# A change to a kernel

A Trainium2 kernel in Tile. Each change is traced through the code before it is run; then its result is given, and at the end why.

## The inputs

From the reference program:

~~~python
D_MODEL = 1024
BATCH = 1
SEQ = 1024
DEPTH = 1
DA_HEADS = 8
DA_HEAD_DIM = 64
DA_V_DIM = 2 * DA_HEAD_DIM
DA_QK_WIDTH = 2 * DA_HEADS * DA_HEAD_DIM
DA_WIDTH = DA_HEADS * DA_V_DIM
GLA_HEADS = 4
GLA_K_DIM = 128
GLA_V_DIM = 256
GLA_QK_WIDTH = GLA_HEADS * GLA_K_DIM
GLA_WIDTH = GLA_HEADS * GLA_V_DIM
GLA_GATE_RANK = 16
GLA_GATE_NORMALIZER = 16.0
GLA_CHUNK = 64
MIX_WIDTH = DA_WIDTH + GLA_WIDTH
Q_BLOCK = 128
NORM_EPS = 1e-6
IN_SPLITS = (DA_QK_WIDTH, DA_QK_WIDTH, DA_WIDTH, DA_WIDTH,
             GLA_QK_WIDTH, GLA_QK_WIDTH, GLA_WIDTH, GLA_WIDTH, GLA_GATE_RANK)
IN_WIDTH = sum(IN_SPLITS)
kernel_name = "hymba_diffattn_gla_sandwich"
_drawn_inputs = setup_inputs
def setup_inputs(seed: int = 0) -> dict:
    key = jax.random.key(seed)
    ks = jax.random.split(key, 14)
    f32 = jnp.float32
    L = DEPTH
    return {
        "x": jax.random.normal(ks[0], (BATCH, SEQ, D_MODEL), f32),
        "pre_norm_g": 1.0 + 0.02 * jax.random.normal(ks[1], (L, D_MODEL), f32),
        "post_norm_g": 1.0 + 0.02 * jax.random.normal(ks[2], (L, D_MODEL), f32),
        "w_in": jax.random.normal(ks[3], (L, D_MODEL, IN_WIDTH), f32) * D_MODEL ** -0.5,
        "w_gk_up": jax.random.normal(ks[4], (L, GLA_GATE_RANK, GLA_QK_WIDTH), f32) * GLA_GATE_RANK ** -0.5,
        "b_gk": 0.01 * jax.random.normal(ks[5], (L, GLA_QK_WIDTH), f32),
        "lambda_q1": 0.1 * jax.random.normal(ks[6], (L, DA_HEAD_DIM), f32),
        "lambda_k1": 0.1 * jax.random.normal(ks[7], (L, DA_HEAD_DIM), f32),
        "lambda_q2": 0.1 * jax.random.normal(ks[8], (L, DA_HEAD_DIM), f32),
        "lambda_k2": 0.1 * jax.random.normal(ks[9], (L, DA_HEAD_DIM), f32),
        "attn_subln_g": 1.0 + 0.02 * jax.random.normal(ks[10], (L, DA_V_DIM), f32),
        "gla_norm_g": 1.0 + 0.02 * jax.random.normal(ks[11], (L, GLA_V_DIM), f32),
        "w_out": jax.random.normal(ks[12], (L, MIX_WIDTH, D_MODEL), f32) * MIX_WIDTH ** -0.5,
    }
def setup_inputs(seed=0):
    import zlib
    import numpy as np
    out = dict(_drawn_inputs(seed))
    spreads = {}
    factors = {'post_norm_g': 3.944,
     'b_gk': 8.0,
     'lambda_q1': 4.685,
     'lambda_k2': 8.0,
     'attn_subln_g': 5.6,
     'gla_norm_g': 5.111}
    for name, (base, spread) in spreads.items():
        noise = np.random.default_rng([zlib.crc32(name.encode()), seed]).standard_normal(out[name].shape)
        drawn = base * np.exp(spread * noise) if base else spread * noise
        out[name] = __import__('jax').numpy.asarray(drawn.astype(out[name].dtype))
    for name, factor in factors.items():
        out[name] = (out[name] * factor).astype(out[name].dtype)
    return out
~~~

## The kernel

This version passes the check below. Parts that the changes do not touch are left out, as marked.

~~~python
from contextlib import ExitStack, nullcontext
import concourse.bass as bass
import concourse.tile as tile
from concourse import mybir
from concourse.masks import make_identity
from concourse._compat import with_exitstack
F32 = mybir.dt.float32
F32R = mybir.dt.float32r
AF = mybir.ActivationFunctionType
ALU = mybir.AluOpType
PSUM = bass.MemoryType.PSUM
P = 128
S = 1024
D = 1024
NT = S // P
KT = D // P
HB = 4
DA_HEADS = 8
GLA_HEADS = 4
EPS = 1e-6
BIG = 1e30
LAM_INIT = 0.2
QA, KA, VA, GA, QB, KB, VB, GB, GKL = 0, 1024, 2048, 3072, 4096, 4608, 5120, 6144, 7168
GK_RANK = 16
QSCALE = 128.0 ** -0.5
# ... lines 26 to 43 left out
):
    nc = tc.nc
    act, dve, pool, pe, sp = nc.scalar, nc.vector, nc.gpsimd, nc.tensor, nc.sync
    def fp(t):
        return t.bitcast(F32)
    def cols(half):
        return slice(half * 512, half * 512 + 512)
    const = ctx.enter_context(tc.tile_pool(name="const", bufs=1))
    pre_g = const.tile([P, KT], F32, name="pre_g")
    ident = const.tile([P, P], F32, name="ident")
    make_identity(nc, ident)
    eps_t = const.tile([P, 1], F32, name="eps_t")
    pool.memset(eps_t, EPS)
    ones = const.tile([P, P], F32R, name="ones")
    pool.memset(fp(ones), 1.0)
    NZ = 512
    maskt = const.tile([P, NZ + P], F32, name="maskt")
# ... lines 61 to 65 left out
    dsteps = [const.tile([P, NT], F32, name=f"dstep{g}") for g in range(GLA_HEADS)]
    bgk = const.tile([P, GLA_HEADS], F32, name="bgk")
    sub_g = const.tile([P, 1], F32, name="sub_g")
    gla_g = const.tile([P, 2], F32, name="gla_g")
    lam = const.tile([P, 1], F32, name="lam")
    lams = const.tile([P, 2], F32, name="lams")
# ... lines 72 to 84 left out
    psum = ctx.enter_context(tc.tile_pool(name="psum", bufs=1, space=PSUM))
    def bank(i, shape, name):
        return psum.tile(shape, F32, tag=f"b{i}", name=name)
    free = list(range(8))
    def take_bank(shape, name):
        i = free.pop(0)
        return bank(i, shape, name), i
    def mm(*a, **k):
        tc.keep_in_program_order(pe.matmul(*a, **k))
    def tr(dst, src):
        tc.keep_in_program_order(pe.transpose(dst, src, ident))
    edge = ctx.enter_context(tc.tile_pool(name="edge", bufs=1, side="right"))
    pool.memset(edge.tile([P, 120], F32, name="edge"), 0.0)
    hw = ctx.enter_context(tc.tile_pool(name="hw", bufs=1, side="right", reuse_waits="tile"))
    hpool_cm = tc.tile_pool(name="hpool", bufs=1, side="right")
    hpool = hpool_cm.__enter__()
    H = {}
    def block(n):
        if n not in H:
            pool_h, pieces = (hpool, 1) if n in ("s3", "s4") else (hw, 2)
            H[n] = [
                [
                    pool_h.tile(
# ... lines 108 to 114 left out
    def at(part, j):
        per = HB // len(part)
        return part[j // per][:, j % per]
    for n in ("h11", "h12"):
        block(n)
    kp = ctx.enter_context(tc.tile_pool(name="kp", bufs=1))
    ap_cm = tc.tile_pool(name="ap", bufs=1)
    ap = ap_cm.__enter__()
    def t2k(tag, bufs, name, dt=F32, shape=(P, 512)):
        return ap.tile(list(shape), dt, tag=tag, name=name, bufs=bufs)
    def t_c(name, dt=F32):
        return t2k("c", 4, name, dt)
    def t_st(name, dt=F32):
        return t2k("st", 4, name, dt)
# ... lines 129 to 133 left out
    for h in (0, 4):
        pairs += [("VA", h, VA + h * P), ("VA", h + 2, VA + h * P + 256)]
        pairs += [(n, h + 2, c + h * P + 256) for n, c in (("KA", KA), ("QA", QA)) if not h]
        pairs += [(n, 4, c + 512) for n, c in (("KA", KA), ("QA", QA)) if h]
    pairs += [("GA", g, GA + g * P) for g in range(0, DA_HEADS, 2)]
    pairs += [("KA", 6, KA + 768), ("QA", 6, QA + 768)]
    def wide(p):
        return pairs[p][0] in ("VA", "VB")
    raws = {}
    def load_raw(p, halves=(0, 1)):
        if p >= len(pairs):
            return
        c0 = pairs[p][2]
        for kh in halves:
            if kh not in raws.setdefault(p, {}):
                r = ap.tile([P, HB, 256], F32, tag="raw", name="w_raw", bufs=4)
                rows = slice(kh * 512, kh * 512 + 512)
                sp.dma_start(r, w_in[0, rows, c0 : c0 + 256].rearrange("(k p) c -> p k c", p=P))
                raws[p][kh] = r
    EARLY = 5
    order = [(0, 1), (1, 1), (0, 2), (1, 2), (2, 1), (3, 1), (2, 2), (3, 2), (4, 1), (4, 2)]
    n_early = len(order)
    y, z = len(pairs) - 2, len(pairs) - 1
    groups = []
    for p in range(y):
        if wide(p) and p % 2:
            groups[-1].append(p)
        else:
            groups.append([p])
    for prev, group in zip([[]] + groups, groups):
        for n in (1, 2, 5, 6, 4, 7):
            if (group[0], n) not in order[:n_early]:
                order += [(p, n) for p in group]
            if n == (7 - len(group) if group[0] < EARLY else 2):
                order += [(p, 3) for p in prev]
    i = order.index((1, 4))
    order[i : i + 2] = order[i + 1], order[i]
    order += [(y, 1), (y, 2), (y - 1, 3), (y, 5), (z, 1), (z, 2), (z, 5), (y, 6), (z, 6), (y, 4)]
    order += [(y, 7), (z, 4), (z, 7), (y, 3), (z, 3)]
    LEAD = 8
    ws, ws_wide, early = {}, {}, {}
    def load_early(p):
        c0 = pairs[p][2]
        if wide(p):
            early[p] = [kp.tile([P, HB, 256], F32, tag=f"ks{i}", name="w_early") for i in range(2)]
        else:
            r = kp.tile([P, 2, HB, P], F32, tag="ks0", name="w_early")
            early[p] = [r[:, 0], r[:, 1]]
        for kh, r in enumerate(early[p]):
            rows = slice(kh * 512, kh * 512 + 512)
            n = 256 if wide(p) else P
            sp.dma_start(r, w_in[0, rows, c0 : c0 + n].rearrange("(k p) c -> p k c", p=P))
    def prepare(i):
        if i >= len(order) or i in ws:
            return
        if i < 4:
            act_ins, dve_ins = normed[0][:2]
            with tc.issue_after(act_ins.ins), tc.issue_after(dve_ins.ins):
                make_weights(i)
        else:
            make_weights(i)
    def fetch_raw(p, n, i):
        if not wide(p):
            load_raw(p)
            if i >= n_early:
                load_raw(p + 1)
        elif p >= 4 or p == 0:
            load_raw(p)
            if p and n == 1:
                load_raw(p + 1)
            if n == 4:
                load_raw(p + 2, (0,))
                if p == 0:
                    load_raw(3, (0,))
            elif n == 7:
                if p == 0:
                    load_raw(3, (1,))
                else:
                    load_raw(p + 2, (1,))
        else:
            if n == 5:
                load_raw(2, (1,))
            elif n == 4:
                load_raw(4, (0,))
            elif n == 7:
                load_raw(4, (1,))
    def make_weights(i):
        p, n = order[i]
        if wide(p) and p % 2:
            ws[i] = ws_wide[p - 1, n]
            return
        if p in early and n < 3:
            src = early[p][n - 1]
        else:
            fetch_raw(p, n, i)
            if wide(p):
                (b11, b21), (b12, b22) = ([raws[q].get(kh) for kh in range(2)] for q in (p, p + 1))
            else:
                top, bot = raws[p][0], raws[p][1]
                b11, b12 = top[:, :, :P], top[:, :, P:]
                b21, b22 = bot[:, :, :P], bot[:, :, P:]
            def sub(dst, a, b):
                dve.tensor_tensor(dst, a, b, ALU.subtract)
                return dst
            if n == 5:
                src = sub(b11, b12, b11)
            elif n == 6:
                src = sub(b11, b22, b11)
            elif n == 4:
                src = sub(b21, b21, b11)
            elif n == 7:
                src = sub(b12, b22, b12)
            else:
                src = {1: b11, 2: b21, 3: b22}[n]
        if wide(p):
            w = [ap.tile([P, HB, 256], F32R, tag="ring", name="w", bufs=NRING) for _ in range(2)]
            ws_wide[p, n] = w
        else:
            w2 = ap.tile([P, 2, HB, P], F32R, tag="ring", name="w", bufs=NRING)
            w = [w2[:, 0], w2[:, 1]]
        act.copy(w[0], src)
        dve.tensor_tensor(w[1], src, fp(w[0]), ALU.subtract)
        ws[i] = w
    LEFT = {1: "h11", 2: "h12", 3: "s4", 4: "h22", 5: "s1", 6: "s2", 7: "s3"}
    NRING = 5
    def multiply(i, ps, start):
        p, n = order[i]
        hi, lo = H[LEFT[n]]
        w = ws.pop(i)
        if not wide(p):
            for j, (a, b) in enumerate(((0, hi), (1, hi), (0, lo))):
                for k in range(HB):
                    mm(
                        ps, w[a][:, k, :], at(b, k),
                        start=(start and j == 0 and k == 0), stop=(j == 2 and k == HB - 1),
                        skip_group_check=not start,
                    )
            return
        for j, (a, b) in enumerate(((0, hi), (1, hi), (0, lo))):
            for k in range(HB):
                for t in range(2):
                    c = (p % 2 * 2 + t) * P
                    mm(
                        ps[:, t * 256 : t * 256 + 256], at(b, k)[:, c : c + P], w[a][:, k, :],
                        start=(start and j == 0 and k == 0 and t == 0),
                        stop=(j == 2 and k == HB - 1), skip_group_check=True,
                    )
    decs = {}
    def take(kind, n, half, unit, c):
        cs = cols(half)
        if kind in ("QA", "KA"):
            h = n + unit
            ending = made[0] > len(order) - LEAD
            if ending and order[made[0] - 1][1] == 7:
                raw = ap.tile([P, 2, 512], F32R, tag="raw", name="qk_st", bufs=4)
                hi, lo = raw[:, 0], raw[:, 1]
            else:
                hi, lo = t_st("qk_hi", F32R), c.bitcast(F32R)
            scale = -0.125 if kind == "QA" else 1.0
            act.activation(hi, c, AF.Copy, scale=scale)
            dve.scalar_tensor_tensor(lo, c, scale, fp(hi), ALU.mult, ALU.subtract)
            d = qk_d["q" if kind == "QA" else "k"][h]
            for t, src in enumerate((hi, lo)):
                for m in range(2):
                    ins = sp.dma_start(d[m, t, :, cs], fp(src)[64 * m : 64 * m + 64])
                    if ending:
                        tc.keep_in_program_order(ins)
        elif kind in ("GA", "GB"):
            g = t_st("g")
            act.activation(g, c, AF.Exp, scale=-1.0)
            act.activation(g, g, AF.Ln, bias=1.0)
            act.activation(g, g, AF.Exp, scale=-1.0)
            dve.tensor_tensor(c, c, g, ALU.mult)
            d = g_d[n + unit] if kind == "GA" else gg_d[n][unit]
            sp.dma_start(d[:, cs], c)
        elif kind == "QB":
            g = n + unit
            e_q, _ = decs[g]
            qd = t_st("gqd")
            dve.scalar_tensor_tensor(c, c, QSCALE, e_q[:, cs], ALU.mult, ALU.mult)
            dve.tensor_tensor(
                qd.rearrange("p (n i) -> p n i", i=P),
                c.rearrange("p (n i) -> p n i", i=P),
                dsteps[g][:, half * 4 : half * 4 + 4].unsqueeze(2).to_broadcast([P, 4, P]),
                ALU.mult,
            )
            for t, src in enumerate((c, qd)):
                sp.dma_start(gq_d[g][t, :, cs], src)
        else:
            g = n + unit
            dve.tensor_tensor(c, c, decs[g][1][:, cs], ALU.mult)
            sp.dma_start(gq_d[g][2, :, cs], c)
    def take_values(p, half, unit, p0, p1):
        kind, n, _ = pairs[p - p % 2]
        tiles = slice(half * 4 + p % 2 * 2, half * 4 + p % 2 * 2 + 2)
        p0, p1 = (t.rearrange("p (n u c) -> p u n c", u=2, c=P) for t in (p0, p1))
        if kind == "VB":
            st = t_st("gv_st").rearrange("p (u n c) -> p u n c", u=2, c=P)
            dve.tensor_tensor(st, p0, p1, ALU.add)
            for u in range(2):
                sp.dma_start(gv_d[n + unit][u, :, tiles, :], st[:, u])
        else:
            c, hi = t_c("c"), t_st("v_hi", F32R)
            c, hi, lo = (
                t.rearrange("p (u n c) -> p u n c", u=2, c=P) for t in (c, hi, c.bitcast(F32R))
            )
            dve.tensor_tensor(c, p0, p1, ALU.add)
            act.copy(hi, c)
            dve.tensor_tensor(lo, c, fp(hi), ALU.subtract)
            for t, src in enumerate((hi, lo)):
                for u in range(2):
                    sp.dma_start(v_d[n + 2 * unit + u][t, :, tiles, :], fp(src[:, u]))
    sums = {}
    def step(i):
        p, n = order[i]
        kind, m, _ = pairs[p]
        def snap(k, ps):
            other = k == "s3" and (wide(p) or p >= len(pairs) - 2)
            b[k] = t_c("s") if other else t2k("s", 4, "s")
            act.copy(b[k], ps)
        b = sums.setdefault(p, {})
        name = {1: "x", 2: "y", 5: "z", 6: "x", 4: "y", 7: "x", 3: "z"}[n]
        if n in (1, 2, 4, 5):
            b[name], b["i" + name] = take_bank([P, 512], name)
        ps = b[name]
        multiply(i, ps, n not in (6, 7, 3))
        def done(half, unit, p0, p1):
            if wide(p):
                return take_values(p, half, unit, p0, p1)
            c = t_c("c")
            dve.tensor_tensor(c, p0, p1, ALU.add)
            take(kind, m, half, unit, c)
        if n == 1:
            snap("s1", ps)
        elif n == 2:
            done(0, 0, ps, b["s1"])
            free.append(b["iy"])
        elif n == 6:
            snap("s2", ps)
        elif n == 7:
            snap("s3", ps)
            free.append(b["ix"])
            done(1, 1, b["z"], b["s3"])
            done(1, 0, b["y"], b["s3"])
            free.append(b["iy"])
        elif n == 3:
            done(0, 1, ps, b["s2"])
            free.append(b["iz"])
    dec_n = [0]
    def t_dec(name):
        dec_n[0] += 1
        return kp.tile([P, S], F32, tag=("k0", "k1", "q0", "q1")[dec_n[0] % 4], name=name)
    xs, x2 = [], []
    def load_x(st):
        if st < 4:
            if st % 2 == 0:
                tag = ("s3_hi0", "s3_lo0")[st // 2]
                x2.append(hpool.tile([P, 2, D], F32, tag=tag, name="x2"))
            xt = x2[-1][:, st % 2, :]
        else:
            xt = t_dec("xt")
        sp.dma_start(xt, x[0, st * P : (st + 1) * P, :])
        xs.append(xt)
    def scale_x(st, cs, engine=pool):
        x_cs = xs[st][:, cs]
        return engine.tensor_scalar(x_cs, x_cs, norms[st], 1.0, ALU.mult, ALU.mult)
    norms, normed = {}, []
    def norm_x(*sts):
        n = len(sts)
        ssq = const.tile([P, 4, n], F32, tag=f"ssq{sts[0]}", name="ssq", bufs=1)
        for i, st in enumerate(sts):
            junk = hw.tile([P, D], F32, tag=("s2_hi0", "s2_lo0")[st % 2], name="junk")
            ins = act.activation(
                junk, xs[st], AF.Square, scale=D**-0.5, accum_out=ssq[:, 0, i : i + 1]
            )
            if n == 1:
                tc.keep_in_program_order(ins)
        pin = tc.keep_in_program_order if n == 1 else None
        normed[:] = [rstd(nc, ssq[:, :, :n], ssq[:, 0, :n], eps_t, pin)]
        for i, st in enumerate(sts):
# ... lines 414 to 418 left out
    for st in range(4):
        load_x(st)
    sp.dma_start(pre_g, pre_norm_g[0].rearrange("(k p) -> p k", p=P))
    load_raw(0)
    for st in range(4, 8):
        load_x(st)
    load_raw(1)
    load_early(2)
    load_early(4)
    for st in range(4):
        norm_x(st)
    for st in range(4):
        scale_x(st, cols(1))
    def put(ps, k, dst, j):
        hi, lo = dst
        act.activation(at(hi, j), ps, AF.Copy, scale=pre_g[:, k : k + 1])
        dve.scalar_tensor_tensor(
            at(lo, j), ps, pre_g[:, k : k + 1], fp(at(hi, j)), ALU.mult, ALU.subtract
        )
    f1 = [hpool.tile([P, HB, 512], F32, tag=f"s4_{n}0", name=f"f1{n}") for n in ("hi", "lo")]
    def first(h):
        ps = [take_bank([P, 512], "xT") for _ in range(HB)]
# ... lines 441 to 444 left out
        hi, lo = H[("h11", "h12")[h]]
        for j in range(HB):
            put(ps[j][0], h * HB + j, (hi, lo), j)
            if h:
                act.activation(f1[h][:, j], ps[j][0], AF.Copy, scale=pre_g[:, h * HB + j : h * HB + j + 1])
            else:
                pool.tensor_tensor(f1[h][:, j], fp(at(hi, j)), fp(at(lo, j)), ALU.add)
            free.append(ps[j][1])
    def parts(n, j, f):
        hi, lo = block(n)
        act.copy(at(hi, j), f)
        dve.tensor_tensor(at(lo, j), f, fp(at(hi, j)), ALU.subtract)
    def blocks(j):
        pss = []
        for k in (j, j + HB):
            ps, i = take_bank([P, 512], "xT")
            for n in range(4):
                tr(ps[:, n * P : (n + 1) * P], xs[4 + n][:, k * P : (k + 1) * P])
            pss.append(ps)
            free.append(i)
        k = j + HB
        h21 = t_c("h21")
        act.activation(h21, pss[0], AF.Copy, scale=pre_g[:, j : j + 1])
        put(pss[1], k, block("h22"), j)
        s1 = t_c("s1")
        dve.scalar_tensor_tensor(s1, pss[1], pre_g[:, k : k + 1], h21, ALU.mult, ALU.add)
        parts("s1", j, s1)
        h11 = f1[0][:, j]
        dve.tensor_tensor(h21, h11, h21, ALU.subtract)
        dve.tensor_tensor(h11, s1, h11, ALU.subtract)
        parts("s2", j, h11)
        parts("s3", j, h21)
    made = [0]
    fill = []
    wo_todo = [(e % 16, dh) for e in range(8, 24) for dh in range(2)]
    wo_open = []
    def wo_step(n):
        if n in (1, 6) and wo_open:
            e, dh, raw = wo_open.pop()
            hi = t_c("wo_hi", F32R)
            act.copy(hi, raw)
            lo = raw.bitcast(F32R)
            dve.tensor_tensor(lo, raw, fp(hi), ALU.subtract)
            for t, src in enumerate((hi, lo)):
                sp.dma_start(wod[e][t][:, cols(dh)], fp(src))
        if n in (2, 4) and wo_todo:
            e, dh = wo_todo.pop(0)
            raw = ap.tile([P, 512], F32, tag="t4", name="wo_raw", bufs=1)
            sp.dma_start(raw, w_out[0, e * P : (e + 1) * P, cols(dh)])
            wo_open.append((e, dh, raw))
    def go(n):
        for _ in range(n):
            i = made[0]
            if i == len(order):
                return
            made[0] = i + 1
            for a in range(4):
                prepare(i + a)
            step(i)
            if order[i][0] > EARLY and not (wide(order[i][0]) and order[i][0] % 2):
                wo_step(order[i][1])
            if fill and next(fill[0], 0) == 0:
                fill.pop(0)
    prepare(0)
# ... lines 509 to 521 left out
    s4 = [kp.tile([P, 2, 512], F32, tag=f"k{i}", name="s4") for i in range(2)]
    for j in range(HB):
        dve.tensor_tensor(s4[j // 2][:, j % 2], f1[1][:, j], f1[0][:, j], ALU.subtract)
    for j in range(HB):
        parts("s4", j, s4[j // 2][:, j % 2])
    gkl = kp.tile([P, S], F32R, tag="ks0", name="gkl")
    ku = kp.tile([P, 2, 512], F32R, tag="ks1", name="ku")
    up, keep = ku[:, 0], fp(ku)[:, 1]
    def low_rank():
        R = GK_RANK
# ... lines 532 to 535 left out
        wl2 = kp.tile([P, KT + HB, 64], F32R, tag="q0", name="wl2")
# ... lines 537 to 539 left out
        pool.memset(fp(wl2), 0.0)
        dve.tensor_tensor(wd, wl[:, HB:], wl[:, :HB], ALU.subtract)
        for dst, src in ((wl2[:, :KT], wl), (wl2[:, KT:], wd)):
            dve.tensor_copy(dst[:, :, :R], src)
            dve.tensor_tensor(dst[:, :, 32 : 32 + R], src, fp(dst[:, :, :R]), ALU.subtract)
        pool.memset(fp(gkl), 0.0)
        pool.memset(fp(up), 0.0)
        dve.tensor_copy(up[0:R], gk_up)
        dve.tensor_copy(up[32 : 32 + R], gk_up)
        dve.tensor_tensor(up[64 : 64 + R], gk_up, fp(up[0:R]), ALU.subtract)
        dve.tensor_tensor(up[96 : 96 + R], gk_up, fp(up[0:R]), ALU.subtract)
        go(2)
        for half in range(2):
# ... lines 553 to 555 left out
            for part in range(2):
                for o, n in terms:
                    for k in range(HB):
                        mm(
                            ps[:64], wl2[:, o + k, :], at(H[n][part], k),
                            start=(part == 0 and o == 0 and k == 0),
                            stop=(part == 1 and o != 0 and k == HB - 1),
                        )
            free.append(i)
            low = t_c("low")[:R]
            act.copy(low, ps[32 : 32 + R])
            dve.tensor_tensor(low, low, ps[:R], ALU.add)
            dve.tensor_copy(gkl[0:R, cs], low)
            dve.tensor_copy(gkl[64 : 64 + R, cs], low)
            dve.tensor_tensor(gkl[32 : 32 + R, cs], low, fp(gkl[0:R, cs]), ALU.subtract)
            dve.tensor_tensor(gkl[96 : 96 + R, cs], low, fp(gkl[0:R, cs]), ALU.subtract)
            go(1)
    def decay(g):
        b, t = t_dec("b"), t_dec("t")
        for half in range(2):
# ... lines 576 to 578 left out
            act.activation(t[:, cs], ps, AF.Abs, bias=bgk[:, g : g + 1])
            dve.tensor_scalar(b[:, cs], ps, bgk[:, g : g + 1], 0.0, ALU.add, ALU.min)
            free.append(i)
        act.activation(t, t, AF.Exp, scale=-1.0)
        act.activation(t, t, AF.Ln, bias=1.0)
        dve.tensor_tensor(t, b, t, ALU.subtract)
        for half in range(2):
            cs = cols(half)
            dve.tensor_tensor_scan(b[:, cs], keep, t[:, cs], 0.0, ALU.mult, ALU.add)
        b4 = b.rearrange("p (n c i) -> p n c i", c=2, i=64)
        dstep = dsteps[g]
        last = const.tile([P, NT, 2], F32, tag="last", name="last", bufs=2)
        dve.tensor_copy(last, b4[:, :, :, 63])
        dve.tensor_tensor(
            b4[:, :, 0, :], b4[:, :, 0, :],
            last[:, :, 0:1].to_broadcast([P, NT, 64]), ALU.subtract,
        )
        dve.tensor_copy(dstep[:, 0:1], last[:, 0, 0:1])
        dve.tensor_tensor(dstep[:, 1:], last[:, 1:, 0], last[:, :-1, 1], ALU.add)
        act.activation(dstep, dstep, AF.Exp, scale=1.0 / 16)
        act.activation(t, b, AF.Exp, scale=-1.0 / 16)
        act.activation(b, b, AF.Exp, scale=1.0 / 16)
        decs[g] = b, t
    go(6)
    sp.dma_start(bgk, b_gk[0].rearrange("(t p) -> p t", p=P))
# ... lines 604 to 608 left out
    sp.dma_start(sub_g, attn_subln_g[0].rearrange("(p o) -> p o", o=1))
    dve.tensor_scalar(sub_g, sub_g, 1.0 - LAM_INIT, None, ALU.mult)
    sp.dma_start(gla_g, gla_norm_g[0].rearrange("(t p) -> p t", p=P))
    lam4 = t_c("lam4").rearrange("p (a b) -> p a b", b=128)[:, :, :64]
    for i, src in enumerate((lambda_q1, lambda_k1, lambda_q2, lambda_k2)):
        sp.dma_start(lam4[:, i, :], src[0:1, :].to_broadcast([P, 64]))
    for i in range(2):
        dve.tensor_tensor(lam4[:, 2 * i, :], lam4[:, 2 * i, :], lam4[:, 2 * i + 1, :], ALU.mult)
        dve.tensor_reduce(lams[:, i : i + 1], lam4[:, 2 * i, :], mybir.AxisListType.X, ALU.add)
    act.activation(lams, lams, AF.Exp)
    dve.tensor_tensor(lam, lams[:, 0:1], lams[:, 1:2], ALU.subtract)
    dve.tensor_scalar(lam, lam, LAM_INIT, None, ALU.add)
    go(order.index((8, 2)) - made[0])
    go(2)
    decay(2)
# ... lines 624 to 626 left out
    def gla_loads(g, half):
        if g < GLA_HEADS and (g, half) not in loaded:
            cs = cols(half)
            kq = kp.tile([P, 2, 512], F32, tag="q0", name="kq")
            v = kp.tile([P, 2, 4, P], F32, tag="k0", name="gv")
            qd = kp.tile([P, 512], F32, tag="q1", name="gqd")
# ... lines 633 to 639 left out
    def gla(g):
        u = None
        for half in range(2):
            cs = cols(half)
            kq, v, qd = gla_loads(g, half)
            gates = kp.tile([P, 2, 512], F32, tag="ks1", name="gg")
            yield
            o = kp.tile([P, 2, 512], F32, tag="ks0", name="go")
            an = kp.tile([P, 2, 4, P], F32, tag="k1", name="gan")
            a, kn = an[:, 0], an[:, 1]
            pa, ib = take_bank([P, 4, P], "pa")
            for i in range(4):
                c = slice(i * P, i * P + P)
                mm(pa[:, i, :], kq[:, 0, c], kq[:, 1, c], start=True, stop=True)
            free.append(ib)
            act.copy(a, pa)
            pool.affine_select(
                a, a, [[0, 4], [1, P]], ALU.is_ge, 0.0, base=0, channel_multiplier=-1
            )
            pk, ib = take_bank([P, 4, P], "pk")
            for i in range(4):
                tr(pk[:, i, :], kq[:, 0, i * P : i * P + P])
            free.append(ib)
            act.copy(kn, pk)
            for t in range(2):
                sp.dma_start(gates[:, t], gg_d[g][t, :, cs])
# ... lines 666 to 669 left out
            for m in range(2):
# ... lines 671 to 678 left out
                for i in range(min(2, NT - 1 - n)):
                    u1, u = u, ap.tile([P, 256], F32, tag="gu", name="gu", bufs=5)
                    if u1 is None:
                        dve.tensor_copy(u, kv[:, i])
                    else:
                        dve.scalar_tensor_tensor(
                            u, u1, dsteps[g][:, n + i : n + i + 1], kv[:, i], ALU.mult, ALU.add
                        )
                    us.append(u)
                free.append(ib)
            yield
            yield
            for m in range(2):
                po, ib = take_bank([P, 2, 256], "gpo")
                for i in range(2):
                    c = slice((2 * m + i) * P, (2 * m + i + 1) * P)
                    for t in range(2):
                        oc = po[:, t, i * P : (i + 1) * P]
                        mm(
                            oc, v[:, t, 2 * m + i, :], a[:, 2 * m + i, :],
                            start=True, stop=(us[2 * m + i] is None),
                        )
                        if us[2 * m + i] is not None:
                            u_t = us[2 * m + i][:, t * P : (t + 1) * P]
                            mm(oc, u_t, qd[:, c], start=False, stop=True)
                act.copy(o[:, :, m * 256 : m * 256 + 256], po)
                free.append(ib)
            yield
            gla_loads(*((g, 1) if half == 0 else (g + 1, 0)))
            sqs = kp.tile([P, 2, 512], F32, tag="k1", name="sqs")
            for t in range(2):
                act.activation(sqs[:, t], o[:, t], AF.Square)
            sq = t_c("sq")
            dve.tensor_tensor(sq, sqs[:, 0], sqs[:, 1], ALU.add)
            hl = kp.tile([P, 2, 512], F32R, tag="k1", name="sq_hl")
            act.copy(hl[:, 0], sq)
            dve.tensor_tensor(hl[:, 1], sq, fp(hl[:, 0]), ALU.subtract)
            yield
            yield
# ... lines 718 to 721 left out
            r = t_c("r")
            act.activation(r, ms, AF.Ln, bias=eps_t, scale=1.0 / 256)
            free.append(ib)
            act.activation(r, r, AF.Exp, scale=-0.5)
            m_hi = gates.bitcast(F32R)
            for t in range(2):
                dve.scalar_tensor_tensor(
                    o[:, t], o[:, t], gla_g[:, t : t + 1], r, ALU.mult, ALU.mult
                )
                dve.tensor_tensor(o[:, t], o[:, t], gates[:, t], ALU.mult)
                act.copy(m_hi[:, t], o[:, t])
                m_lo = o[:, t].bitcast(F32R)
                dve.tensor_tensor(m_lo, o[:, t], fp(m_hi[:, t]), ALU.subtract)
                for i, src in enumerate((m_hi[:, t], m_lo)):
                    sp.dma_start(
                        mixe[half * 4 : half * 4 + 4, i, :, 2 * g + t, :].rearrange("s p c -> p s c"),
                        fp(src).rearrange("p (s c) -> p s c", c=P),
                    )
            yield
    def chain(*streams):
        for st in streams:
            yield from st
    def load_qk(h, n, half):
        if h % 2 and half == 0 and n != "q":
            t = smps[0].tile([P, 2, 512], F32R, tag=f"{n}0", name=f"{n}0")
        else:
            t = kp.tile([P, 2, 512], F32R, tag=f"{n}{half}", name=f"{n}{half}")
# ... lines 749 to 757 left out
    qk, smps, qk_load = {}, [], []
    go(order.index((12, 5)) - made[0])
    fill.append(chain(*(gla(g) for g in range(GLA_HEADS))))
    go(len(order) - made[0] - LEAD)
    for _ in fill[0] if fill else ():
        pass
# ... lines 764 to 771 left out
    def weights(e):
        i = e % 8
        wo[e] = [
            hw.tile(
                [P, D], F32R, tag=f"{('h11', 'h12', 's1', 'h22')[i // 2]}_{n}{i % 2}", name=f"wo_{n}"
            )
            for n in ("hi", "lo")
        ]
        for t in range(2):
            ins = sp.dma_start(fp(wo[e][t]), wod[e][t])
            if E + 6 <= e < 2 * E:
                tc.keep_in_program_order(ins)
    n_mix = [0]
    def mix_tiles():
        n_mix[0] += 1
        return [
            hw.tile([P, 8, P], F32R, tag=f"s2_{n}{n_mix[0] % 2}", name=f"m_{n}")
            for n in ("hi", "lo")
        ]
    def mix(st):
        part = mix_tiles()
        for t in range(2):
            ins = sp.dma_start(fp(part[t]), mixe[st, t])
            if st < 2:
                tc.keep_in_program_order(ins)
        return part
# ... lines 798 to 804 left out
    go(3)
    assert not wo_todo and not wo_open
    ap_cm.__exit__(None, None, None)
    hpool_cm.__exit__(None, None, None)
    order_b = list(free)
    assert len(order_b) == 8
    SC, TR, PO, Y = order_b[:3], order_b[3:5], order_b[5], order_b[6:]
    def merge(*streams):
        now = [st[0] for st in streams]
        live = [iter(st[3]) for st in streams]
        until = [None] * len(streams)
        while any(live):
            ready = [i for i, it in enumerate(live) if it and (until[i] is None or until[i]())]
            i = min(ready, key=lambda i: now[i])
            now[i] = max(now[i], min(now[k] for k in ready))
            c = next(live[i], None)
            until[i] = None
            if c is None:
                live[i] = None
            elif callable(c):
                until[i] = c
            else:
                begin, end, cost, _ = streams[i]
                now[i] += c * (end - begin) / cost
    smp_cm = tc.tile_pool(name="sm", bufs=1, reuse_waits="tile")
    smp = smp_cm.__enter__()
    smps.append(smp)
    pp = ctx.enter_context(tc.tile_pool(name="pp", bufs=1, side="right", reuse_waits="tile"))
    stored, last_mix = [], {}
    def pin(first, ins):
        if first:
            tc.keep_in_program_order(ins)
    def parts_of(n):
        return [(0, max(n, 256))] if n <= 512 else [(0, 512), (512, max(n, 768))]
    def load_v(h):
        v = [smp.tile([P, NT, P], F32R, tag="v", name=f"v{t}", bufs=4) for t in range(2)]
        for t in range(2):
            with tc.issue_after(qk_load[0]) if h else nullcontext():
                ins = sp.dma_start(fp(v[t]), v_d[h][t])
            if h == 0:
                tc.keep_in_program_order(ins)
        return v
    v_first = load_v(0)
    n_sc, n_tr = [0], [0]
    def sc_bank(name, shape):
        n_sc[0] += 1
        return bank(SC[n_sc[0] % 3], shape, name)
    def tr_bank(name, shape):
        n_tr[0] += 1
        return bank(TR[n_tr[0] % 2], shape, name)
    w, used, scored, opened = {}, set(), [], {}
    def scores(h, qb):
        n = (qb + 1) * P
        qc = slice(qb % 4 * P, qb % 4 * P + P)
        st = const.tile([P, 6], F32, tag="stt", name="stt", bufs=4)
        p0 = pp.tile([P, n], F32, tag=f"p0_{qb}", name="p0", bufs=1 + (qb > 5))
        p1 = smp.tile([P, S], F32, tag="p1", name="p1", bufs=2)
        for m, p in enumerate((p0, p1)):
            q = qk[h, "q", qb // 4][:, m, qc]
            parts = parts_of(n)
            if h == DA_HEADS - 1 and (qb, m) in ((1, 1), (0, 0), (0, 1)):
                parts = [(0, 512)]
            for i, (a, b) in enumerate(parts):
# ... lines 868 to 877 left out
                e = min(b, n)
                last = i == len(parts) - 1
                behind = tc.issue_after(lowest[0]) if (h, qb) == (0, NT - 2) else nullcontext()
                with behind:
                    ins = dve.tensor_tensor_reduce(
                        p[:, a:e], sc[:, : e - a],
                        maskt[:, NZ + P - (e - a) :] if last else maskt[:, : e - a],
                        1.0, 3e38 if i == 0 else st[:, 4 + m : 5 + m], ALU.add, ALU.min,
                        st[:, m : m + 1] if last else st[:, 4 + m : 5 + m],
                    )
# ... lines 888 to 890 left out
                if last:
                    act.activation(
                        p[:, :n], p[:, :n], AF.Exp, bias=st[:, m : m + 1], scale=-1.0,
                        accum_out=st[:, 2 + m : 3 + m],
                    )
# ... lines 896 to 922 left out
    def blocks_of(kt, half):
        return range(max(kt - 4 * half, 0), 4)
    def turn(h, half, kts):
        pt = tr_bank("wtr", [P, 512])
        n = 0
        for kt in kts:
            for i in blocks_of(kt, half):
                tr(pt[:, n : n + P], w[h, 4 * half + i][:, kt * P : (kt + 1) * P])
                n += P
        hi = smp.tile([P, 512], F32R, tag="wt_hi", name="wt_hi", bufs=3)
        lo = smp.tile([P, 512], F32R, tag="wt_lo", name="wt_lo", bufs=3)
        act.copy(hi[:, :n], pt[:, :n])
        dve.tensor_tensor(lo[:, :n], pt[:, :n], fp(hi[:, :n]), ALU.subtract)
        return hi, lo
    def weigh(po, half, kts, v, wt):
        hi, lo = wt
        n = 0
        for kt in kts:
            ns = len(blocks_of(kt, half)) * P
            for i, (a, b) in enumerate(((v[0], hi), (v[1], hi), (v[0], lo))):
                mm(
                    po[:, 512 - ns :], a[:, kt, :], b[:, n : n + ns],
                    start=(kt == 0 and i == 0), stop=(kt >= 4 * half and i == 2),
                    skip_group_check=True,
                )
            n += ns
    def attn_norm(h, half, o):
        if h < DA_HEADS - 1:
            gate = smp.tile([P, 512], F32, tag="gate", name="gate", bufs=2)
        else:
            gate = kp.tile([P, 512], F32, tag=("q1", "k1")[half], name="gate")
        with tc.issue_after(qk_load[0]):
            sp.dma_start(gate, g_d[h][:, cols(half)])
        sq = smp.tile([P, 512], F32, tag="r", name="sq", bufs=1)
        hl = smp.tile([P, 512], F32R, tag="sq_hl", name="sq_hl", bufs=1)
        fold = smp.tile([P, 512], F32, tag="fold", name="fold", bufs=1)
# ... lines 959 to 972 left out
        r = smp.tile([P, 512], F32, tag="r", name="r", bufs=1)
        act.activation(r, ms, AF.Ln, bias=eps_t, scale=1.0 / P)
        act.activation(r, r, AF.Exp, scale=-0.5)
# ... lines 976 to 984 left out
    def all_values():
        AHEAD = 2
# ... lines 987 to 992 left out
        def norm_step():
            while norms_todo:
                c = next(norms_todo[0], None)
                if c is not None:
                    return
                norms_todo.pop(0)
        for i, (h, half, kts) in enumerate(units):
# ... lines 1000 to 1010 left out
            if kts == (0,):
                o = smp.tile([P, 512], F32, tag="o", name="o", bufs=3)
# ... lines 1013 to 1031 left out
    wop = ctx.enter_context(tc.tile_pool(name="wop", bufs=1, side="right", reuse_waits="tile"))
    mix_load = []
    def load_mix(st, e, n, pool_d=None):
        rows = slice(st * P, (st + 1) * P)
        if pool_d:
            raw = pool_d.tile([P, 4, P], F32, tag="m_raw", name="m_raw", bufs=4)
        else:
            raw = wop.tile([P, 4, P], F32, tag="m_raw", name="m_raw", bufs=4)
        mix_load[:] = [sp.dma_start(raw[:, :n, :], md[:, e : e + n, rows]).ins]
        return raw
    def mix_part(st, e, n, raw=None, pool_d=None):
        raw = load_mix(st, e, n, pool_d) if raw is None else raw
        if pool_d:
            hi, lo = (
                pool_d.tile([P, 4, P], F32R, tag=f"m_{p}", name=f"m_{p}", bufs=4) for p in ("hi", "lo")
            )
        else:
            hi, lo = mix_tiles()
        pin(pool_d, act.copy(hi[:, :n, :], raw[:, :n, :]))
        dve.tensor_tensor(lo[:, :n, :], raw[:, :n, :], fp(hi[:, :n, :]), ALU.subtract)
        return hi, lo
    def last_part(st, part):
        src = last_mix[st // 4][:, st % 4 * P : st % 4 * P + P]
        hi, lo = part
        pin(True, act.copy(hi[:, 3, :], src))
        dve.tensor_tensor(lo[:, 3, :], src, fp(hi[:, 3, :]), ALU.subtract)
    def times(ps, part, e0, dh, e, last):
        mh, ml = part
        hi, lo = wo[e]
        for i, (a, b) in enumerate(((mh, hi), (ml, hi), (mh, lo))):
            mm(
                ps, a[:, e - e0, :], b[:, cols(dh)],
                start=(e == e0 and i == 0), stop=(e == last and i == 2),
            )
    def y_bank(st, dh, name):
        return bank(Y[dh], [P, 512], name)
    def y_tile(ps):
        y = smp.tile([P, 512], F32, tag="yst", name="yst", bufs=2)
        act.copy(y, ps)
        return y
    def out_early():
        part = mix0
        ps = [y_bank(0, dh, "ypart") for dh in range(2)]
# ... lines 1075 to 1083 left out
        for st in range(1, NT - 1):
# ... lines 1085 to 1095 left out
        ps = [y_bank(NT - 1, dh, "ypart") for dh in range(2)]
# ... lines 1097 to 1107 left out
        for n, st in enumerate(ENDS):
# ... lines 1109 to 1126 left out
        for n, st in enumerate(ENDS[:2]):
# ... lines 1128 to 1132 left out
        for st in ENDS[:2]:
# ... lines 1134 to 1141 left out
    def sums_of(n):
        if n not in sums_so_far:
            yp = sums_so_far[n] = kp.tile([P, 2, 512], F32, tag=("k0", "ks0", "q0")[n], name="yp")
            for dh in range(2):
                sp.dma_start(yp[:, dh], yd[ENDS[n]][dh])
        return sums_so_far[n]
    def mix_pair(n):
        hi, lo = (t.rearrange("p (a b) c -> p a b c", b=4) for t in mix_tiles())
        for i, st in enumerate(ENDS[n : n + 2]):
            raw = load_mix(st, 4, 3)
            act.copy(hi[:, i, :3], raw[:, :3])
            dve.tensor_tensor(lo[:, i, :3], raw[:, :3], fp(hi[:, i, :3]), ALU.subtract)
            parts_d[st] = hi[:, i], lo[:, i]
    def early_ends():
        for e in range(4, 7):
            last_times(ENDS[2], 0, parts_d[ENDS[2]], e)
        for st in ENDS[:2]:
            last_part(st, parts_d[st])
            for dh in range(2):
                last_times(st, dh, parts_d[st], 7)
        seed(ENDS[2], 1, PO, sums_of(2)[:, 1])
        for st in ENDS[2:4]:
            last_part(st, parts_d[st])
    parts_d, ps_d = {}, {}
    opened.update(dict.fromkeys(Y))
    LAST, ENDS = 2, [4, 5, 6, 7, 0, 1, 2, 3]
    def open_bank(b):
        if b not in opened:
            opened[b] = bank(b, [P, 512], "yps")
            mm(opened[b], ones, wo[4][0][:, :512], start=True, stop=True)
    def seed(st, dh, b, yp):
        open_bank(b)
        ps = ps_d[st, dh] = opened.pop(b, None) or bank(b, [P, 512], "yps")
        opened[b] = None
        pin(b not in Y, act.copy(ps, yp))
    def last_times(st, dh, part, e):
        mh, ml = part
        hi, lo = wo[e]
        for i, (a, b) in enumerate(((mh, hi), (ml, hi), (mh, lo))):
            mm(
                ps_d[st, dh], a[:, e - 4, :], b[:, cols(dh)],
                start=False, stop=(e == 7 and i == 2), skip_group_check=True,
            )
    T = 8 * 36.0
    LAG, SOON = 34.0, 2.0
# ... lines 1187 to 1196 left out
    fin = ctx.enter_context(tc.tile_pool(name="fin", bufs=3, reuse_waits="tile"))
    post_g = fin.tile([P, D], F32, name="post_g", bufs=1)
# ... lines 1199 to 1201 left out
    def fetch(n):
        if n >= NT:
            return
        st = ENDS[n]
        if n > 3:
            raws_d[n] = load_mix(st, 4, 3, fin)
        if n > 2:
            yps[n] = [fin.tile([P, 512], F32, name="yp", bufs=6) for _ in range(2)]
            for dh in range(2):
                sp.dma_start(yps[n][dh], yd[st][dh])
        if n >= NT - LAST:
            xts[n] = fin.tile([P, D], F32, name="xt", bufs=2)
            sp.dma_start(xts[n], x[0, st * P : st * P + P, :])
    def prime(n):
        if n < 3 or n >= NT:
            return
        st = ENDS[n]
        if n > 3:
            parts_d[st] = mix_part(st, 4, 3, raws_d[n], fin)
            last_part(st, parts_d[st])
        for dh in range(2):
            seed(st, dh, banks[(2 * n + dh) % 8], yps[n][dh])
    def finish(n):
        st = ENDS[n]
        rows = slice(st * P, (st + 1) * P)
        y = fin.tile([P, D], F32, name="y")
        ssq = const.tile([P, 4, 1], F32, tag="end_ssq", name="ssq", bufs=3)
        for dh in range(2):
            for e in range((8, 8, 7 - 3 * dh)[n] if n < 3 else 4, 8):
                last_times(st, dh, parts_d[st], e)
            junk = fin.tile([P, 512], F32, name="junk", bufs=2)
# ... lines 1233 to 1257 left out
    for n in range(NT):
        prime(n + 2)
        fetch(n + 4)
        finish(n)
def rstd(nc, t, s, eps, pin=None):
    pin = pin or (lambda ins: ins)
    pin(nc.scalar.activation(t[:, 1], s, AF.Ln, bias=eps))
    exp = pin(nc.scalar.activation(t[:, 1], t[:, 1], AF.Exp, scale=-0.5))
    half = pin(nc.vector.tensor_scalar(t[:, 2], s, eps, -0.5, ALU.add, ALU.mult))
# ... lines 1267 to 1277 left out
_INS = [
# ... lines 1279 to 1281 left out
_TC = {"schedule_with_timeline_sim": True}
_OUTS = [((1, 1024, 1024), "float32")]
def kernel(**inputs):
# ... lines 1285 to 1291 left out
    for name in _INS:
        a = _np.ascontiguousarray(inputs[name])
        arrays[f"in_{name}_dram"] = a
        args.append(nc.dram_tensor(f"in_{name}_dram", a.shape, _mybir.dt.from_np(a.dtype), kind="ExternalInput").ap())
    for i, (shape, dtype) in enumerate(_OUTS):
        dt = _mybir.dt.from_np(_np.dtype(dtype))
        args.append(nc.dram_tensor(f"out_{i}_dram", shape, dt, kind="ExternalOutput").ap())
# ... lines 1299 to 1304 left out
~~~

## The check

Each version is built for the chip and then run in the instruction-level simulator with its race detector on. The run must end, and the outputs must be finite and agree with the reference within bounds. A version can fail by a data race, a semaphore race, a deadlock, NaN or inf, wrong values, a read of memory that it has not written, or a refusal by the build. The simulator fills memory that was never written with NaN and refuses most reads of bytes that still belong to an earlier tile. Tile gives a tile its slot at its first write; tiles of one tag take their slots in the order in which the code first writes them, while other ready work may be reordered; a deadlock over slots is found when the kernel is built.

## Change 1, to the kernel above

~~~diff
--- before.py
+++ after.py
@@ -160,16 +160,13 @@
             groups[-1].append(p)
         else:
             groups.append([p])
-    for prev, group in zip([[]] + groups, groups):
-        for n in (1, 2, 5, 6, 4, 7):
-            if (group[0], n) not in order[:n_early]:
-                order += [(p, n) for p in group]
-            if n == (7 - len(group) if group[0] < EARLY else 2):
-                order += [(p, 3) for p in prev]
-    i = order.index((1, 4))
-    order[i : i + 2] = order[i + 1], order[i]
-    order += [(y, 1), (y, 2), (y - 1, 3), (y, 5), (z, 1), (z, 2), (z, 5), (y, 6), (z, 6), (y, 4)]
-    order += [(y, 7), (z, 4), (z, 7), (y, 3), (z, 3)]
+    for group, after in zip(groups, groups[1:] + [[]]):
+        for n in (1, 2, 5, 6, 7, 4, 3):
+            order += [(p, n) for p in group if (p, n) not in order]
+            if n == 7 and len(group) == 1 and after:
+                order += [(p, 1) for p in after[:1]]
+    order += [(y, 1), (y, 2), (y, 5), (z, 1), (z, 2), (z, 5), (y, 6), (z, 6), (y, 7)]
+    order += [(z, 7), (y, 4), (z, 4), (y, 3), (z, 3)]
     LEAD = 8
     ws, ws_wide, early = {}, {}, {}
     def load_early(p):
@@ -195,27 +192,25 @@
     def fetch_raw(p, n, i):
         if not wide(p):
             load_raw(p)
-            if i >= n_early:
+            if i >= n_early and n > 1:
                 load_raw(p + 1)
         elif p >= 4 or p == 0:
             load_raw(p)
             if p and n == 1:
                 load_raw(p + 1)
-            if n == 4:
+            if n == 7:
                 load_raw(p + 2, (0,))
+            elif n == 4:
                 if p == 0:
-                    load_raw(3, (0,))
-            elif n == 7:
-                if p == 0:
-                    load_raw(3, (1,))
+                    load_raw(3)
                 else:
                     load_raw(p + 2, (1,))
         else:
             if n == 5:
                 load_raw(2, (1,))
+            elif n == 7:
+                load_raw(4, (0,))
             elif n == 4:
-                load_raw(4, (0,))
-            elif n == 7:
                 load_raw(4, (1,))
     def make_weights(i):
         p, n = order[i]
@@ -279,19 +274,19 @@
                         stop=(j == 2 and k == HB - 1), skip_group_check=True,
                     )
     decs = {}
-    def take(kind, n, half, unit, c):
+    def take(kind, n, half, unit, src, c):
         cs = cols(half)
         if kind in ("QA", "KA"):
             h = n + unit
             ending = made[0] > len(order) - LEAD
-            if ending and order[made[0] - 1][1] == 7:
+            if ending and order[made[0] - 1][1] in (7, 4):
                 raw = ap.tile([P, 2, 512], F32R, tag="raw", name="qk_st", bufs=4)
                 hi, lo = raw[:, 0], raw[:, 1]
             else:
                 hi, lo = t_st("qk_hi", F32R), c.bitcast(F32R)
             scale = -0.125 if kind == "QA" else 1.0
-            act.activation(hi, c, AF.Copy, scale=scale)
-            dve.scalar_tensor_tensor(lo, c, scale, fp(hi), ALU.mult, ALU.subtract)
+            act.activation(hi, src, AF.Copy, scale=scale)
+            dve.scalar_tensor_tensor(lo, src, scale, fp(hi), ALU.mult, ALU.subtract)
             d = qk_d["q" if kind == "QA" else "k"][h]
             for t, src in enumerate((hi, lo)):
                 for m in range(2):
@@ -300,17 +295,17 @@
                         tc.keep_in_program_order(ins)
         elif kind in ("GA", "GB"):
             g = t_st("g")
-            act.activation(g, c, AF.Exp, scale=-1.0)
+            act.activation(g, src, AF.Exp, scale=-1.0)
             act.activation(g, g, AF.Ln, bias=1.0)
             act.activation(g, g, AF.Exp, scale=-1.0)
-            dve.tensor_tensor(c, c, g, ALU.mult)
+            dve.tensor_tensor(c, src, g, ALU.mult)
             d = g_d[n + unit] if kind == "GA" else gg_d[n][unit]
             sp.dma_start(d[:, cs], c)
         elif kind == "QB":
             g = n + unit
             e_q, _ = decs[g]
             qd = t_st("gqd")
-            dve.scalar_tensor_tensor(c, c, QSCALE, e_q[:, cs], ALU.mult, ALU.mult)
+            dve.scalar_tensor_tensor(c, src, QSCALE, e_q[:, cs], ALU.mult, ALU.mult)
             dve.tensor_tensor(
                 qd.rearrange("p (n i) -> p n i", i=P),
                 c.rearrange("p (n i) -> p n i", i=P),
@@ -321,15 +316,20 @@
                 sp.dma_start(gq_d[g][t, :, cs], src)
         else:
             g = n + unit
-            dve.tensor_tensor(c, c, decs[g][1][:, cs], ALU.mult)
+            dve.tensor_tensor(c, src, decs[g][1][:, cs], ALU.mult)
             sp.dma_start(gq_d[g][2, :, cs], c)
-    def take_values(p, half, unit, p0, p1):
+    def take_values(p, half, unit, p0, p1=None):
         kind, n, _ = pairs[p - p % 2]
         tiles = slice(half * 4 + p % 2 * 2, half * 4 + p % 2 * 2 + 2)
-        p0, p1 = (t.rearrange("p (n u c) -> p u n c", u=2, c=P) for t in (p0, p1))
+        p0, p1 = (
+            t if t is None else t.rearrange("p (n u c) -> p u n c", u=2, c=P) for t in (p0, p1)
+        )
         if kind == "VB":
             st = t_st("gv_st").rearrange("p (u n c) -> p u n c", u=2, c=P)
-            dve.tensor_tensor(st, p0, p1, ALU.add)
+            if p1 is None:
+                act.copy(st, p0)
+            else:
+                dve.tensor_tensor(st, p0, p1, ALU.add)
             for u in range(2):
                 sp.dma_start(gv_d[n + unit][u, :, tiles, :], st[:, u])
         else:
@@ -337,9 +337,11 @@
             c, hi, lo = (
                 t.rearrange("p (u n c) -> p u n c", u=2, c=P) for t in (c, hi, c.bitcast(F32R))
             )
-            dve.tensor_tensor(c, p0, p1, ALU.add)
-            act.copy(hi, c)
-            dve.tensor_tensor(lo, c, fp(hi), ALU.subtract)
+            if p1 is not None:
+                dve.tensor_tensor(c, p0, p1, ALU.add)
+                p0 = c
+            act.copy(hi, p0)
+            dve.tensor_tensor(lo, p0, fp(hi), ALU.subtract)
             for t, src in enumerate((hi, lo)):
                 for u in range(2):
                     sp.dma_start(v_d[n + 2 * unit + u][t, :, tiles, :], fp(src[:, u]))
@@ -352,17 +354,19 @@
             b[k] = t_c("s") if other else t2k("s", 4, "s")
             act.copy(b[k], ps)
         b = sums.setdefault(p, {})
-        name = {1: "x", 2: "y", 5: "z", 6: "x", 4: "y", 7: "x", 3: "z"}[n]
-        if n in (1, 2, 4, 5):
+        name = {1: "x", 2: "y", 5: "z", 6: "x", 4: "x", 7: "x", 3: "z"}[n]
+        if n in (1, 2, 5):
             b[name], b["i" + name] = take_bank([P, 512], name)
         ps = b[name]
-        multiply(i, ps, n not in (6, 7, 3))
-        def done(half, unit, p0, p1):
+        multiply(i, ps, n in (1, 2, 5))
+        def done(half, unit, p0, p1=None):
             if wide(p):
                 return take_values(p, half, unit, p0, p1)
             c = t_c("c")
-            dve.tensor_tensor(c, p0, p1, ALU.add)
-            take(kind, m, half, unit, c)
+            if p1 is not None:
+                dve.tensor_tensor(c, p0, p1, ALU.add)
+                p0 = c
+            take(kind, m, half, unit, p0, c)
         if n == 1:
             snap("s1", ps)
         elif n == 2:
@@ -372,10 +376,10 @@
             snap("s2", ps)
         elif n == 7:
             snap("s3", ps)
+            done(1, 1, b["z"], b["s3"])
+        elif n == 4:
+            done(1, 0, ps)
             free.append(b["ix"])
-            done(1, 1, b["z"], b["s3"])
-            done(1, 0, b["y"], b["s3"])
-            free.append(b["iy"])
         elif n == 3:
             done(0, 1, ps, b["s2"])
             free.append(b["iz"])
~~~

### Trace

1. The diff, hunk by hunk.
- `order`: products per group become 1,2,5,6,7,4,3, and `(p+1,1)` goes in after a single pair's 7. The tail is new. Consumers of `order` are affected, among them `prepare`, `step` and `wo_step`.
- `fetch_raw`: prefetch points for tag `raw` (4 slots) move.
- `take`: new `src`, which may be PSUM. `qk_st` (tag `raw`) is used at n=7 and n=4.
- `take_values`: `p1=None` path, where ACT and DVE read PSUM directly.
- `step`: product 4 accumulates on bank `x` with `start=False`, and no `y` bank is taken for it.
- `step` end: `ix` is freed at n=4.

2. Arithmetic. Old: `done(1,0,y,s3)` gave P4 + (P1+P6+P7). New: bank `x` holds P1+P6+P7 and product 4 adds to it, which is the same sum. The in-place weights are independent: n=7 writes `b12` from `b22,b12`, and n=4 writes `b21` from `b21,b11`. Both still follow 5 and 6.

The Trainium skill, "PSUM — Partial Sum Buffer", states that a matmul without the first flag adds where the written-bit is set. The bank index stays out of `free` until n=4, so no other start clears the bits. Values hold.

3. Operands. `scalar_tensor_tensor(lo, src, scale, fp(hi))`, `tensor_tensor(c, src, g)` and `tensor_tensor(lo, p0, fp(hi))` each have one PSUM input, which the same skill page gives as the VectorE limit. The ACT read of `src` produces `hi` or `g`, which DVE consumes, so those two readers of the bank are ordered by data.

In the ending at n=4, `c = t_c("c")` is made but never written. It therefore never takes a slot, and nothing reads it.

4. PSUM count. After the ten early steps x0..x4 are held, 5 banks. (0,5) and (1,5) raise that to 7. (0,4) and (1,4) free two banks, (0,3) and (1,3) two more. One bank always remains for `low_rank` and `decay`. Later groups hold at most 5, so `free.pop(0)` does not run dry.

5. Tag `raw`.
- Group 0,1: n=7 frees `b12` and loads (2,0). n=4 frees `b11,b21` and loads both halves of 3. n=3 frees `b22`, and (2,5) loads (2,1). Each half is loaded before its product.
- Single p before wide q: (q,1) asks for q+1 while p and q fill the four slots. Those loads need the weights of (p,4) and (p,3), which read only p's tiles, so no cycle forms.
- Tail, with L = `len(order)`: `qk_st` at L-6, L-5, L-4, L-3 takes slots freed by the weights at L-4, L-3, L-2, L-1. Those need ring slots five back, already multiplied. This closes.

6. Pair numbering. The columns up to `GKL` are 7168/256 = 28 pairs. The printed lines add 4+4+4+2 = 14, so they are pairs 14..27: VA, VA, KA2, QA2, VA, VA, KA4, QA4, four GA, KA6, QA6. The lines defining pairs 0..13 are left out. Pairs 16 and 17 are consecutive singles, both above `EARLY`.

7. `wo_step` is unchanged but keyed on n. It loads at `n in (2, 4)`: `raw = ap.tile(..., tag="t4", name="wo_raw", bufs=1)`, then `wo_open.append`. It drains at `n in (1, 6)` with `wo_open.pop()`, which takes the last entry. In the old order the calls alternated: 2 load, 6 drain, 4 load, next 1 drain. One `wo_raw` was open at a time. Does the new order keep that alternation?

By hand for 16, 17, 18 (the wide group 14,15 ends 7,7,4,4,3,3 and inserts nothing):
- (16,1): pops the tile loaded at (14,4).
- (16,2): load. (16,6): pop. The list is empty if it was in step.
- (16,7): nothing. (17,1): nothing to pop.
- (16,4): load A. (16,3): nothing.
- (17,2): load B. The list is [A, B].
- (17,6): pops B, with `hi = t_c("wo_hi")` and `act.copy(hi, raw)`.
- (17,7): nothing. (18,1): pops A.

`wo_todo` has 32 entries. Pairs 6..14 use at most 18 before pair 16, so these loads are issued. Any earlier run of single pairs above 5 gives the same pattern sooner, for example (6,4), (7,2), (7,6), (8,1). The alternation is broken.

8. Following that to its end. B's DMA needs the single `t4` slot, which A holds. A is released only after `act.copy(hi, raw)`, the subtract and the store for A.

A's `hi` is a tag `c` tile whose first write stands at (18,1). B's `hi` is also a tag `c` tile, first written at (17,6), earlier in the code. Tiles of one tag are first written in code order, so A's copy cannot go ahead of B's copy. B's copy reads B's `raw`, which has no slot until A is released.

The cycle is B load → A release → A `hi` write → B `hi` write → B load. Reordering other ready work does not break it, because both links are slot orders within a tag. The `c` tile of `done(1,1,...)` at (17,7) is stuck behind B's `hi` as well.

9. Does tracing stop earlier? Each eligible pair still gives two load points and two pop points. Pairs 6..27, less the odd wide ones, give up to 40 load points for 32 entries, so `assert not wo_todo and not wo_open` holds. `order.index((8, 2))` and `order.index((12, 5))` both exist. The inserted `(p, 1)` has p ≥ 5 and is skipped later by `not in order`, so there are no duplicates.

10. Remaining places.
- Tag `s` (4 slots) holds at most s2 and s3 of p plus s1 of p+1.
- Step (5,2) sits at index 36 against 35 before, and (8,2) to (9,2) is seven steps in both orders.
- (0,3), the first reader of `s4`, moves from index 20 to 18. The `go` counts in lines 509 to 521, 604 to 608, 624 to 626 and 798 to 804 are left out and are not judged.

11. Weighing. Arithmetic, PSUM bits, bank count, operands and `raw` slots close. The fault from steps 7 and 8 is certain on every schedule: two `wo_raw` tiles are open on a one-slot tag and drained last-in first, with their `wo_hi` tiles ordered the opposite way on tag `c`. A deadlock over slots is found at build, before any simulation. The unwritten `c` tile and the left-out `go` counts rank below it as mere possibilities. The forecast is that the build reports a deadlock.

Verdict before the run: it deadlocks (chance of passing: 5 in 100).

### Result

The version deadlocked.

~~~text
DeadlockException: Deadlock detected!
Tile wo_raw_1984 (needed by I-1985, InstDMACopy from kernel.py::497) is waiting for a slot of tag 't4' of pool 'ap' (bufs=1); all of that tag's slots are held by wo_raw_1938.
Tile w_2141 (needed by I-2142, InstTensorCopy from kernel.py::249) is waiting for a slot of tag 'ring' of pool 'ap' (bufs=5); all of that tag's slots are held by w_2025, w_2050, w_2074, w_2095, w_2115.
Tile w_raw_2230 (needed by I-2231, InstDMACopy from kernel.py::151) is waiting for a slot of tag 'raw' of pool 'ap' (bufs=4); all of that tag's slots are held by w_raw_1896, w_raw_2046, w_raw_2048, w_raw_2228.
If the tiles on a line above must be live at the same time, raise bufs= for their tag or give some of them another tag.
  line 1303, in kernel: with _tile.TileContext(nc, **_TC) as tc:
~~~

## Trying a fix

Steps 7 and 8 found it: wo_raw_1984 is the load at (p+1, 2), waiting for the one t4 slot held by wo_raw_1938, loaded at (p, 4). The ring wait of w_2141 and raw wait of w_raw_2230 follow. The second drain must fall between those loads.

~~~diff
--- before.py
+++ after.py
@@ -484,5 +484,5 @@
     wo_open = []
     def wo_step(n):
-        if n in (1, 6) and wo_open:
+        if n in (2, 6) and wo_open:
             e, dh, raw = wo_open.pop()
             hi = t_c("wo_hi", F32R)
~~~

Product 2 now drains the tile loaded at the previous product 4, then loads its own; product 6 drains that. At most one wo_raw is open, in single and wide groups. Sixteen eligible pairs use up the 32 entries before the tail, so its order adds no load. The risk left is a fault the deadlock hid, in the tail's raw slots, pinned stores or the left-out go counts; passing is the likelier outcome. Chance of passing: 72 in 100.

The patched version passed the check.

The run confirms that the build no longer deadlocks and that the simulator's check passes; the patched version was not run on a chip. The patch cures the fault. It keeps the new product order and gives up the drain at product 1, so a tile loaded at product 4 holds `t4` until the next group's product 2. That sixteen eligible pairs come before the tail leans on left-out pair lines. Draining the oldest entry with `wo_open.pop(0)` is another place to mend, untested: it would make both tags ask for the same order. The second drain therefore need not fall between the two loads, as the try said it must.

## Why change 1 failed

The rule that decides the case is the check's: tiles of one tag are first written in code order, and a slot is reused only after its release. With one `t4` slot and `wo_open.pop()` taking the newest entry, the two tags ask for opposite orders. The message does not name the tag `c` link. In the old order every load was drained before the next, so the two orders never conflicted.

On a chip. The build stops while the instructions are being ordered, so no program exists and nothing reaches a chip.

The trace in hindsight. Steps 7 and 8 decided the case, and they hold. Steps 6, 7 and 9 rested on left-out lines for pairs 0..13, so the message's tiles cannot be tied to pairs 16 and 17; an earlier run of single pairs is possible, as step 7 allowed. Step 10 left the `go` counts of left-out lines unjudged. The patched version differs from the failing one only in the drain condition of `wo_step`, so its pass settles the doubts of step 11 for the check: the unwritten `c` tile and the `go` counts cause no failure there.

To carry over. When a change reorders a step list, walk every unchanged helper keyed on the step number over two consecutive groups. Check that loads into a `bufs=1` tag and their drains still alternate or, where a load is issued before the earlier one is drained, that the drains follow the order of the loads.
